# A change to a kernel

A Trainium2 kernel in raw Bass. Each change is traced through the code before it is run; then its result is given, and at the end why.

## The inputs

From the reference program:

~~~python
D_MODEL = 2048
BATCH = 1
SEQ = 256
DEPTH = 1
MIX_WIDTH = D_MODEL
ATT_WIDTH = MIX_WIDTH // 2
HGRN_WIDTH = MIX_WIDTH - ATT_WIDTH
HEAD_DIM = 128
N_ATT_HEADS = ATT_WIDTH // HEAD_DIM
N_KV_GROUPS = 2
HEADS_PER_GROUP = N_ATT_HEADS // N_KV_GROUPS
KV_WIDTH = N_KV_GROUPS * HEAD_DIM
CMP_BLOCK = 32
CMP_STRIDE = 16
SEL_BLOCK = 64
N_SEL = 16
WINDOW = 512
Q_BLOCK = 64
FORCE_BONUS = 1.0e4
ROPE_THETA = 10000.0
HGRN_HEAD_DIM = 128
N_HGRN_HEADS = HGRN_WIDTH // HGRN_HEAD_DIM
HGRN_CHUNK = 64
N_EXPERT_GROUPS = 4
EXPERTS_PER_GROUP = 8
N_EXPERTS = N_EXPERT_GROUPS * EXPERTS_PER_GROUP
EXPERT_TOP_K = 2
D_EXPERT = 512
IN_COLS = ATT_WIDTH + 6 * KV_WIDTH + 3 * N_ATT_HEADS + 4 * HGRN_WIDTH
EPS = 1e-6
kernel_name = 'hybrid_nsa_hgrn2_hmoe_block'
_drawn_inputs = setup_inputs
def setup_inputs(seed: int = 0) -> dict:
    key = jax.random.key(seed)
    ks = jax.random.split(key, 32)
    f32 = jnp.float32
    def nrm(k, shape, scale):
        return jax.random.normal(k, shape, f32) * scale
    L, D = DEPTH, D_MODEL
    offset = jax.random.randint(ks[2], (BATCH, 1), 0, 1024, dtype=jnp.int32)
    return {
        'x': nrm(ks[0], (BATCH, SEQ, D), 1.0),
        'c': nrm(ks[1], (BATCH, D), 1.0),
        'positions': offset + jnp.arange(SEQ, dtype=jnp.int32)[None, :],
        'w_ada': nrm(ks[3], (L, D, 6 * D), 0.5 * D ** -0.5),
        'b_ada': nrm(ks[4], (L, 6 * D), 0.02),
        'g_pre_mix': 1.0 + nrm(ks[5], (L, D), 0.05),
        'g_post_mix': 1.0 + nrm(ks[6], (L, D), 0.05),
        'g_pre_ffn': 1.0 + nrm(ks[7], (L, D), 0.05),
        'g_post_ffn': 1.0 + nrm(ks[8], (L, D), 0.05),
        'w_in': nrm(ks[9], (L, D, IN_COLS), D ** -0.5),
        'w_out': nrm(ks[10], (L, MIX_WIDTH, D), MIX_WIDTH ** -0.5),
        'cmp_pe_k': nrm(ks[11], (L, CMP_BLOCK, HEAD_DIM), 0.02),
        'cmp_w1_k': nrm(ks[12], (L, CMP_BLOCK * HEAD_DIM, HEAD_DIM), (CMP_BLOCK * HEAD_DIM) ** -0.5),
        'cmp_w2_k': nrm(ks[13], (L, HEAD_DIM, HEAD_DIM), HEAD_DIM ** -0.5),
        'cmp_pe_v': nrm(ks[14], (L, CMP_BLOCK, HEAD_DIM), 0.02),
        'cmp_w1_v': nrm(ks[15], (L, CMP_BLOCK * HEAD_DIM, HEAD_DIM), (CMP_BLOCK * HEAD_DIM) ** -0.5),
        'cmp_w2_v': nrm(ks[16], (L, HEAD_DIM, HEAD_DIM), HEAD_DIM ** -0.5),
        'hgrn_lb_logits': nrm(ks[17], (L + 1, HGRN_WIDTH), 0.5),
        'hgrn_g_norm': 1.0 + nrm(ks[18], (L, HGRN_WIDTH), 0.05),
        'w_group': nrm(ks[19], (L, D, N_EXPERT_GROUPS), D ** -0.5),
        'b_group': nrm(ks[20], (L, N_EXPERT_GROUPS), 0.01),
        'w_router': nrm(ks[21], (L, D, N_EXPERTS), D ** -0.5),
        'b_router': nrm(ks[22], (L, N_EXPERTS), 0.01),
        'w_gate': nrm(ks[23], (L, N_EXPERT_GROUPS, EXPERTS_PER_GROUP, D, D_EXPERT), D ** -0.5),
        'w_up': nrm(ks[24], (L, N_EXPERT_GROUPS, EXPERTS_PER_GROUP, D, D_EXPERT), D ** -0.5),
        'w_down': nrm(ks[25], (L, N_EXPERT_GROUPS, EXPERTS_PER_GROUP, D_EXPERT, D), D_EXPERT ** -0.5),
    }
def setup_inputs(seed=0):
    import zlib
    import numpy as np
    out = dict(_drawn_inputs(seed))
    spreads = {}
    factors = {'g_post_ffn': 3.885,
     'cmp_pe_k': 64.0,
     'cmp_pe_v': 8.0,
     'b_group': 3.158,
     'b_router': 6.414}
    for name, (base, spread) in spreads.items():
        noise = np.random.default_rng([zlib.crc32(name.encode()), seed]).standard_normal(out[name].shape)
        drawn = base * np.exp(spread * noise) if base else spread * noise
        out[name] = jnp.asarray(drawn.astype(out[name].dtype))
    for name, factor in factors.items():
        out[name] = (out[name] * factor).astype(out[name].dtype)
    return out
~~~

## The kernel

This version passes the check below. Parts that the changes do not touch are left out, as marked.

~~~python
from contextlib import ExitStack
import numpy as np
import concourse.bass as bass
from concourse import mybir
ALU = mybir.AluOpType
ACT = mybir.ActivationFunctionType
AX = mybir.AxisListType.X
F32 = mybir.dt.float32
I32 = mybir.dt.int32
U32 = mybir.dt.uint32
P = 128
D = 2048
S = 256
# ... lines 14 to 20 left out
BLK = 512
# ... lines 22 to 26 left out
CAP = 64
# ... lines 28 to 45 left out
SLOT_LOADS = [
# ... lines 47 to 52 left out
    [("first", q, 0) for q in (1, 3)] + [("HGb", 0), ("out", 0, 1), ("out", 3, 0)],
    [("first", q, 1) for q in (1, 3)] + ["w1k", ("HGb", 1), ("out", 1, 1), ("out", 3, 1)],
    [("first", q, 0) for q in (0, 2)],
    [("first", q, 1) for q in (0, 2)],
# ... lines 57 to 81 left out
    for tt in range(TT):
# ... lines 83 to 110 left out
        self.sem = sem
        self.n = 0
class Lane:
# ... lines 114 to 116 left out
        self.last = None
    def do(self, ins, sig=None):
        sig = sig or self.own
        ins.then_inc(sig.sem, 1)
        sig.n = sig.n + 1
        self.last = (sig, sig.n)
    def settle(self):
        sig, n = self.last
        self.eng.wait_ge(sig.sem, n)
def block_kernel(nc, a, out):
    late_sums = nc.dram_tensor("late_sums", [4 * KT, P], F32, kind="Internal").ap()
    late_rows = nc.dram_tensor("late_rows", [4 * KT, P], F32, kind="Internal").ap()
    with ExitStack() as ctx:
# ... lines 130 to 132 left out
        def sig(name):
            if name in STAGE_OF:
                stages, n = STAGE_OF[name]
                counted = sig(stages)
                assert counted.n == n - 1, name
                return counted
            if name not in sems:
                sems[name] = Signal(ctx.enter_context(nc.semaphore(name)))
            return sems[name]
        def wait(eng, name, n=1):
# ... lines 143 to 145 left out
        def inc(ins, name):
            counted = sig(name)
            ins.then_inc(counted.sem, 1)
            counted.n = counted.n + 1
        ring = sb("ring", [P, HB, 8, BLK])
        RX = sb("RX", [P, 4096])
        RH = sb("RH", [P, 4096])
        RT = sb("RT", [P, 32, 256])
        RN = sb("RN", [P, 5120])
# ... lines 155 to 166 left out
        aff = sb("aff", [P, 4, KT])
# ... lines 168 to 173 left out
        x_t = RX[:, :].rearrange("p (t d) -> p t d", t=TT)
# ... lines 175 to 202 left out
        acc, acc_new, blocks = slot4[:, 0:512], slot4[:, 512:1024], slot4[:, 1024:3072]
        late_sum = [wide[:, :], slot4[:, 1024:2048], wide[:, :], RT[:, THF:THF + 4, :].rearrange("p h t -> p (h t)")] \
            + 2 * [wide[:, :], RT[:, TKC:TKC + 4, :].rearrange("p h t -> p (h t)")]
        cpart, cmps = slot4[:, 3072:3328], slot4[:, 3328:3584]
        z = z[:, 0:2048]
        orec = RG[:, 0, :].rearrange("p (t c) -> p t c", t=TT)
        squares = RT[:, THF:THF + NH, :].rearrange("p h t -> p (h t)")
        y = RH[:, :].rearrange("p (t d) -> p t d", t=TT)
        x_stage = RT[:, THF:THF + NH, :].rearrange("p h t -> p (h t)")
        y_square, x2_square = RN[:, 3328:3328 + BLK], RN[:, 0:D]
        router_s = RN[:, 1024:1600].rearrange("p (k c) -> p k c", k=KT)
        router_a = RN[:, 2304:3328].rearrange("p (k c) -> p k c", k=KT)
        halves_T = RN[:, 3840:3968]
        bias_sum, bias40, bias_diag = RN[:, 3968:4004], RN[:, 4008:4048], RN[0:36, 4052:4088]
        x2T = RT[:, 0:KT, :]
        h2T = x2T
        ysum = RT[:, KT:2 * KT, :].rearrange("p a b -> p (a b)").rearrange("p (t d) -> p t d", t=TT)
        tokT = RN[:, 0:2048].rearrange("p (k s) -> p k s", k=KT)
        onehot = RN[:, 2048:2304].rearrange("p (t s) -> p t s", t=TT)
        hid = RN[:, 2304:2816]
        sil = RN[:, 2816:3328]
        hidT = RN[:, 3328:3584]
        ohw = RN[:, 3584:3840].rearrange("p (t s) -> p t s", t=TT)
        ohwT = RN[:, 3840:4096]
        rows = RG[:, 0, :]
        cw = part[:, 0:2 * NE].rearrange("p (t e) -> p t e", t=TT)
        sel_rstd = part[:, 2 * NE:4 * NE].rearrange("p (t e) -> p t e", t=TT)
        rstd2 = st[:, 40:42]
        blocks_of = lambda w: w.rearrange("p (k c) -> p k c", c=BLK)
        ODD = [blocks_of(RT[:, 0:KT, :].rearrange("p a b -> p (a b)")), blocks_of(RH[:, :])]
# ... lines 233 to 238 stand in the diff
        block = ctx.enter_context(nc.Block())
        def by_rows(w):
            return w.rearrange("p (b q) -> p b q", b=KB)
        def in_rows(w):
            return w.rearrange("p (q b) -> p b q", b=KB)
        def landed(eng, name):
            s, n = PLACE[name]
            eng.wait_ge(sig(f"landed{s}").sem, 16 * sum(TRANSFERS[s][0:n + 1]))
        def free(ins, name):
            ins.then_inc(sig(f"freed{PLACE[name][0]}").sem, 1)
        def used(eng, name):
            s, n = PLACE[name]
            eng.wait_ge(sig(f"freed{s}").sem, n + 1)
        def cols(w, c0, n=BLK):
            v = w.rearrange("(k p) c -> p k c", p=P)
            return [v[:, 0:8, bass.ds(c0, n)], v[:, 8:16, bass.ds(c0, n)]]
        def flat(name):
            s = PLACE[name][0]
            if s >= HB:
                return RT[:, 16 * (s - HB):16 * (s - HB) + 16, :].rearrange("p a b -> p (a b)")
            return ring[:, s, :, :].rearrange("p a b -> p (a b)")
        def rows_of(name, k, n):
            return flat(name)[:, 0:k * n].rearrange("p (k c) -> p k c", k=k)
        @block.sync
        def _(sp):
            def send(name, src):
                s, n = PLACE[name]
                if n:
                    sp.wait_ge(sig(f"freed{s}").sem, n)
                sp.dma_start(rows_of(name, src.shape[1], src.shape[2]), src).then_inc(sig(f"landed{s}").sem, 16)
# ... lines 269 to 284 left out
            def first(q, h):
                send(("first", q, h), win_k[:, 4 * q + 2 * h:4 * q + 2 * h + 2, HEAD_COL:HEAD_COL + HEAD_TILES * P])
# ... lines 287 to 297 left out
            for c in range(5):
# ... lines 299 to 301 left out
                for q, h in [(c, 0), (c, 1)] if c < 3 else [(3, c - 3)]:
                    first(q, h)
# ... lines 304 to 424 left out
            for name, n, tt, c0, c1 in (("out_ready", 1, 0, 0, 1024), ("out_ready", 2, 1, 0, 1024), ("pool_out", 1, 0, 1024, D),
                                        ("out_ready", 3, 1, 1024, 1536), ("out_ready", 4, 1, 1536, D)):
                sp.wait_ge(sig(name).sem, n)
                sp.dma_start(out[tt * P:(tt + 1) * P, c0:c1], x_t[:, tt, c0:c1]).then_inc(sig("stored").sem, 16)
            sp.wait_ge(sig("stored").sem, 80)
        @block.tensor
        def _(pe):
# ... lines 432 to 445 left out
            def first_mod(rs):
                for r in rs:
                    landed(pe, ("head", 0, r))
                    w = rows_of(("head", 0, r), 4, 2 * BLK)
                    for js, m in [(range(4), 0), (range(4), 1)] if r < 3 else [(range(2), 0), (range(2), 1), (range(2, 4), 0), (range(2, 4), 1)]:
                        if js[0] == 2:
                            wait(pe, "head_end", 32)
                        for j in js:
                            last = mm(bank[5 + m][32 * j:32 * j + 32, :], silc[:, 4 * r + j, :], w[:, j, m * BLK:(m + 1) * BLK],
                                      start=r == 0, stop=r == 3, skip_group_check=True)
                    free(last, ("head", 0, r))
            def constant_products(n, first_chunk=False):
                for _ in range(n):
                    mm(bank[0 if first_chunk else 7][:, S + 64:2 * S], ident, cst[:, C_UP:C_UP + 192], start=first_chunk, stop=True,
                       skip_group_check=True)
            def head_columns(c):
# ... lines 462 to 468 left out
                for j in range(2 * n):
                    last = mm(bank[7][:, S + 2 * k0 + j:S + 2 * k0 + j + 1], head_sums[c % 2][:, j * P:(j + 1) * P], ones[:, 0:1], start=c == 0, stop=True,
                              skip_group_check=True)
                last.then_inc(sig("column_sums").sem, 1)
            def late_row(w, out):
                pe.wait_ge(sig("part_ready").sem, 5 + w + 1)
                for j in range(4):
                    last = mm(out[32 * j:32 * j + 32, :], ones[:, 0:32], late_sum[w][:, j * S:(j + 1) * S], start=True, stop=True,
                              skip_group_check=True)
# ... lines 478 to 480 left out
            transpose_tokens("xn_ready", x_t, "x1")
# ... lines 482 to 489 left out
            for c in range(5):
                k0, nk = CHUNKS[c]
                for k in range(k0, k0 + nk):
# ... lines 493 to 497 left out
                    if k % 2 == 0:
                        landed(pe, ("first", q, h))
                    w = rows_of(("first", q, h), 2, HEAD_TILES * P)
# ... lines 501 to 503 left out
                    for n, t in enumerate(tiles):
# ... lines 505 to 507 left out
                        last = mm(half_, w[:, k % 2, t * P:(t + 1) * P], hT[:, k, :],
                                  start=k == 0 and (t == 0 or t % 2 == 1), stop=k == KT - 1, skip_group_check=True)
                        if k == KT - 1 and t == HEAD_TILES - 1:
                            last.then_inc(sig("forget_full").sem, 1)
                    if k % 2 == 1:
                        free(last, ("first", q, h))
            pe.wait_ge(sig("small_w_in").sem, 16)
            pe.wait_ge(sig("head_taken").sem, 2)
            for r in range(4):
                for j in range(4):
                    k = 4 * r + j
                    last = mm(bank[4][32 * j:32 * j + 32, 0:S], wg24[:, k, :], hT[:, k, :], start=r == 0, stop=r == 3,
                              skip_group_check=True)
# ... lines 521 to 531 left out
            def feature_steps(name, ks):
                for k in ks:
# ... lines 534 to 536 left out
                    for m in range(4):
                        last = mm(bank[PAIR[name][m // 2]][:, (m % 2) * S:(m % 2 + 1) * S], w[:, m * P:(m + 1) * P], hT[:, k, :],
                                  start=k == 0 and m % 2 == 0, stop=k == KT - 1, skip_group_check=True)
                    if k % 8 == 7:
                        free(last, (name, k // 8))
            def key_value_steps(name, ks):
                b, b2 = PAIR[name]
                for k in ks:
# ... lines 545 to 547 left out
                    for m in range(2):
                        mm(bank[b][:, m * S:(m + 1) * S], w[:, m * P:(m + 1) * P], hT[:, k, :],
                           start=k == 0 and m == 0, stop=k == KT - 1, skip_group_check=True)
                    for tt in range(TT):
                        last = mm(bank[b2][:, tt * S:(tt + 1) * S], hT[:, k, tt * P:(tt + 1) * P], w[:, 2 * P:4 * P],
                                  start=k == 0 and tt == 0, stop=k == KT - 1, skip_group_check=True)
# ... lines 554 to 572 left out
            def level(n):
# ... lines 574 to 588 left out
                elif s == 64:
                    for tt in range(TT):
                        for h in range(NH):
                            t0 = tt * P
                            last = mm(bank[5][64 * tt:64 * tt + 64, h * 64:(h + 1) * 64], zh[:, h, t0:t0 + 64], zh[:, h, t0 + 64:t0 + P],
                                      start=True, stop=True, skip_group_check=True)
                elif s == 32:
                    for h in range(NH):
                        for tt in range(TT):
                            for q in range(2):
                                t0 = tt * P + q * 64
                                last = mm(bank[3][64 * q:64 * q + 32, (tt * NH + h) * 32:(tt * NH + h + 1) * 32],
                                          zh[:, h, t0:t0 + 32], zh[:, h, t0 + 32:t0 + 64], start=True, stop=True,
                                          skip_group_check=True)
                else:
                    for h in range(NH):
                        for tt in range(TT):
                            for q in range(4):
# ... lines 607 to 609 left out
                                last = mm(bank[4 + n % 2][32 * q:32 * q + 32, (tt * NH + h) * 32:(tt * NH + h + 1) * 32],
                                          kk, qq, start=True, stop=True, skip_group_check=True)
# ... lines 612 to 646 left out
            for v, name in enumerate(("w1k", "w1v")):
# ... lines 648 to 650 left out
                for r in range(8):
                    for j in range(4):
                        q = 4 * r + j
                        last = mm(bank[3][32 * j:32 * j + 32, v * P:(v + 1) * P], blkv[:, q, :], rows_of(name, CMP_LEN, P)[:, q, :],
                                  start=r == 0, stop=r == 7, skip_group_check=True)
# ... lines 656 to 745 left out
                if h + 1 < NH:
                    scores(h + 1)
                if h == 0:
                    gate_steps(0, range(8, 11))
                    wait(pe, "pcT_copied")
                if h > 0:
                    if h == 4:
                        wait(pe, "oT_copied", h - 1)
                        late_row(4, bank[0][:, S:2 * S])
                    gate_steps(h // 2, range(11, KT) if h == 1 else low if h % 2 == 0 else high)
                    if h in (1, 4):
                        wait(pe, "rows_taken", 4 + h // 4)
                    values(h - 1)
                probs_T(h)
            values(NH - 1)
            def mixed(k):
                return RT[:, TQ + k, :] if k < NH else RT[:, THQ + k - NH, :]
            def out_steps(n, h, tts=(0, 1), ks=range(8)):
                landed(pe, ("out", n, h))
                for tt in tts:
                    for k in range(8 * h + ks[0], 8 * h + ks[-1] + 1):
                        if n == 0 and h == 0:
                            wait(pe, "oT_copied", k + 1)
                        last = mm(bank[OUT_BANKS[n][tt]][:, :], mixed(k)[:, tt * P:(tt + 1) * P],
                                  rows_of(("out", n, h), 8, BLK)[:, k % 8, :], start=k == 0, stop=k == KT - 1)
                    if tt == 0 and h == 1:
                        last.then_inc(sig("y_half").sem, 1)
                if 1 in tts and ks[-1] == 7:
                    free(last, ("out", n, h))
            def keep_clock(n, b=4):
                for _ in range(n):
# ... lines 777 to 784 stand in the diff
                    if tt == 1 and c == 0:
                        pe.wait_ge(sig("x2T_dve").sem, 1)
                    if tt == 1 and c == 1:
                        pe.wait_ge(sig("y_copied").sem, 7)
                    if tt == 1 and c == 2:
                        wait(pe, "rank_copied0")
                    if tt == 1 and c == 3:
                        pe.wait_ge(sig("x2T_act").sem, 3)
                    for j in range(4):
                        k = 4 * c + j
                        last = tr(bank[X2_BANKS[4 * tt + c]][:, j * P:(j + 1) * P], x_t[:, tt, k * P:(k + 1) * P], ident)
                    last.then_inc(sig("x2_T").sem, 1)
            def logits(tt, cs=range(4)):
                if cs[0] > 0:
                    pass
                elif tt == 0:
                    pe.wait_ge(sig("y_copied").sem, 6)
                else:
                    wait(pe, "logits_read", 1)
                for c in cs:
                    if c < 2:
                        wait(pe, "x2T_act", 2 * tt + c + 1)
                    else:
                        wait(pe, "x2T_dve", 2 * tt + c - 1)
                    for k in range(4 * c, 4 * c + 4):
                        half_ = 64 * (k % 2)
                        last = mm(bank[2][half_:half_ + 64, P + tt * P:2 * P + tt * P], router_a[:, k, :], x2T[:, k, tt * P:(tt + 1) * P],
                                  start=k < 2, stop=k >= KT - 2, skip_group_check=True)
                if cs[-1] == 3:
                    inc(last, f"logit_halves{tt}")
            def logits_summed(tt):
                wait(pe, f"halves_copied{tt}")
                inc(mm(bank[2][:, 64 * tt:64 * tt + 40], halves_T, cst[:, C_TWO:C_TWO + 40], start=True, stop=True,
                       skip_group_check=True), f"logits{tt}")
# ... lines 819 to 834 left out
            wait(pe, "recT_copied", 4)
            out_steps(0, 1)
            late_row(6, bank[7][:, 0:S])
            out_steps(1, 1)
            out_steps(2, 0)
            wait(pe, "rows_taken", 7)
            late_row(7, bank[7][:, 0:S])
            out_steps(3, 0, (0,))
            wait(pe, "rows_taken", 8)
            out_steps(3, 0, (1,))
            out_steps(2, 1, (0,))
            out_steps(3, 1, (0,))
            for k in range(8):
                out_steps(2, 1, (1,), (k,))
                if 3 <= k < 7:
                    x2_transposed(0, (k - 3,))
            wait(pe, "y_copied", 4)
            wait(pe, "router_folded")
            mm(bank[6][:, 0:36], ones[:, :], bias_sum, start=True, stop=False)
            inc(mm(bank[6][:, 0:36], ones[0:36, :], bias_diag, start=False, stop=True), "router_bias")
            out_steps(3, 1, (1,), (0,))
            logits(0, (0, 1))
            out_steps(3, 1, (1,), (1,))
            logits(0, (2, 3))
            out_steps(3, 1, (1,), (2,))
            logits_summed(0)
            out_steps(3, 1, (1,), (3, 4, 5, 6))
            wait(pe, "y_copied", 1)
            wait(pe, "chosen0")
            inc(mm(bank[3][:, 0:32], cst[:, C_UP:C_UP + P], sel[:, 0, :], start=True, stop=True), "ranks0")
# ... lines 865 to 886 stand in the diff
                elif not isinstance(n, int):
                    pe.wait_ge(sig("gathered_used").sem, (n - 1) * 4)
                for k in range(4 * m, 4 * m + 4):
                    for tt in range(TT):
                        last = mm(bank[GB[m % 3]][:, (k % 4) * P:(k % 4 + 1) * P], x_t[:, tt, k * P:(k + 1) * P],
# ... lines 892 to 900 stand in the diff
                if pieces[0] == 0:
                    pe.wait_ge(sig("ohwT_copied").sem, n)
                    pe.wait_ge(sig("rows_copied").sem, n * 4 + 2)
                for i in pieces:
                    if i >= 4:
                        pe.wait_ge(sig("scatter_added").sem, (n - 1) * 8 + (i - 3))
                    tt, c = i // 4, i % 4
                    mm(bank[4 + i % 4][:, :], ohwT[:, tt * P:(tt + 1) * P], rows[:, c * BLK:(c + 1) * BLK],
                       start=True, stop=True).then_inc(sig("scattered").sem, 1)
            def last_expert(p):
                e = 2 * p + 1
                for n in range(4):
                    w = ODD[n] if n < 2 else ring[:, n, :, :]
                    pe.wait_ge(sig(f"odd_landed{n}" if n < 2 else f"expert_landed{n}").sem, 16 * (p + 1 if n < 2 else e if n == 2 else e + 1))
                    for k in range(8 * (n // 2), 8 * (n // 2) + 8):
                        c = 64 * (k % 2)
                        last = mm(bank[4 * (n % 2)][c:c + 64, :], tokT[:, k, CAP:2 * CAP], w[:, k % 8, :],
                                  start=k < 2, stop=k >= KT - 2, skip_group_check=True)
                    last.then_inc(sig("expert_used").sem, 1)
                pe.wait_ge(sig("ohw").sem, p + 1)
                for tt in range(TT):
                    last = tr(bank[7][:, tt * P:(tt + 1) * P], ohw[:, tt, :], ident)
                last.then_inc(sig("ohwT").sem, 1)
                keep_clock(2, 5)
                pe.wait_ge(sig("hidden").sem, e + 1)
                for f in range(4):
                    last = tr(bank[1][:, f * P:(f + 1) * P], hid[:, f:4 * P:4], ident)
                last.then_inc(sig("hiddenT").sem, 1)
                keep_clock(3, 5)
                pe.wait_ge(sig("rows_copied").sem, e * 2 + 2)
                pe.wait_ge(sig("hiddenT_copied").sem, e + 1)
                for b, ks in ((0, (0, 1)), (1, (0, 1)), (0, (2, 3)), (1, (2, 3))):
                    for k in ks:
                        if b == 0 and k % 2 == 0:
                            pe.wait_ge(sig(f"expert_landed{4 + k // 2}").sem, e * 16 + 16)
                        wdn = ring[:, 4 + k // 2, :, :].rearrange("p (k a) b -> p k (a b)", k=2)[:, k % 2, :]
                        for n in (b, b + 2):
                            last = mm(bank[2 + b][64 * (n // 2):64 * (n // 2) + 64, :], hidT[:, k * CAP:(k + 1) * CAP],
                                      wdn[:, n * BLK:(n + 1) * BLK], start=k == 0, stop=k == 3, skip_group_check=True)
                    if ks[0] == 2:
                        last.then_inc(sig("expert_used").sem, 1)
            def last_scatter(n):
                pe.wait_ge(sig("ohwT_copied").sem, n)
                for i in range(8):
                    tt, c = i // 4, LAST_COLS[i % 4]
                    if i < 2:
                        pe.wait_ge(sig("last_rows").sem, i + 1)
                    if i == 2:
                        pe.wait_ge(sig("rows_copied").sem, n * 4 + 1)
                    if i >= 4:
                        pe.wait_ge(sig("scatter_added").sem, (n - 1) * 8 + (i - 3))
                    mm(bank[4 + i % 4][:, :], ohwT[:, tt * P:(tt + 1) * P], rows[:, c * BLK:(c + 1) * BLK],
                       start=True, stop=True).then_inc(sig("scattered").sem, 1)
            def pair(p, gather_next, scatter_last=True):
                for q in range(2):
                    e = p * 2 + q
                    if q == 1 and not gather_next:
                        pe.wait_ge(sig("scatter_added").sem, p * 8)
                        last_expert(p)
                        return
                    ahead = isinstance(p, int) and e == 1
                    first = isinstance(p, int) and e == 0
# ... lines 963 to 971 stand in the diff
                            wait(pe, "over_read")
                        if k % 8 == 0:
                            for s in range(2):
                                n = 2 * (k // 8) + s
                                if n == 2 and ahead:
                                    wait(pe, "ahead_landed", 16)
                                elif n == 2 and not first:
                                    pe.wait_ge(sig("expert_landed2").sem, e * 16)
                                elif n >= 2:
                                    pe.wait_ge(sig(f"expert_landed{n}").sem, e * 16 + 16)
                                elif q == 0:
                                    pe.wait_ge(sig(f"expert_landed{n}").sem, p * 16 + 16)
                                else:
                                    pe.wait_ge(sig(f"odd_landed{n}").sem, p * 16 + 16)
                        for s in range(2):
                            n = 2 * (k // 8) + s
                            w = AHEAD if ahead and n == 2 else ODD[n] if q == 1 and n < 2 else ring[:, n, :, :]
                            last = mm(bank[0][64 * s:64 * s + 64, :], tokT[:, k, q * CAP:(q + 1) * CAP],
                                      w[:, k % 8, :], start=k == 0, stop=k == KT - 1, skip_group_check=True)
                            if k % 8 == 7:
                                last.then_inc(sig("expert_used").sem, 1)
                    if q == 0 and scatter_last:
                        scatter(p, range(6))
                    if q == 1 and scatter_last:
                        pe.wait_ge(sig("scatter_added").sem, p * 8)
                    if q == 1:
                        pe.wait_ge(sig("onehot").sem, p + 2)
                        for m in range(3):
                            gather_part(p + 2, m)
                    if q == 1:
# ... lines 1002 to 1011 left out
                    if q == 1:
                        gather_part(p + 2, 3)
                    pe.wait_ge(sig("rows_copied").sem, e * 2 + 2)
                    pe.wait_ge(sig("hiddenT_copied").sem, e + 1)
                    for k in range(4):
# ... lines 1017 to 1019 left out
                        for n in (0, 2, 1, 3):
                            last = mm(bank[2 + n % 2][64 * (n // 2):64 * (n // 2) + 64, :], hidT[:, k * CAP:(k + 1) * CAP],
                                      wdn[:, n * BLK:(n + 1) * BLK], start=k == 0, stop=k == 3, skip_group_check=True)
# ... lines 1023 to 1030 left out
            with pe.If(over > 0):
                pe.wait_ge(sig("last_rows").sem, 2)
                pe.wait_ge(sig("rows_copied").sem, 2 * NE + 1)
                wait(pe, "gathered_used", 4 * (NE // 2))
                wait(pe, "scatter_added", 8 * (NE // 2 - 1))
                for tt in range(TT):
                    for c in range(4):
# ... lines 1038 to 1041 left out
                        for j in range(4):
                            k = 4 * c + j
                            last = tr(bank[2 + i % 2][:, j * P:(j + 1) * P], x_t[:, tt, k * P:(k + 1) * P], ident)
# ... lines 1045 to 1073 left out
        def _(act):
# ... lines 1075 to 1080 left out
            for tt in range(TT):
                act.dma_start(x_t[:, tt, :], a["x"][tt * P:(tt + 1) * P, :]).then_inc(sig(f"x_in{tt}").sem, 16)
# ... lines 1083 to 1087 left out
            for tt in range(TT):
                wait(act, f"x_in{tt}", 16)
                do(fn(RH[:, tt * D:(tt + 1) * D], x_t[:, tt, :], ACT.Square, accum_out=st[:, tt:tt + 1]), sig("x_squares"))
# ... lines 1091 to 1097 left out
            for c, (k0, nk) in enumerate(CHUNKS):
# ... lines 1099 to 1102 left out
                for k in range(k0 + nk // 2, k0 + nk):
                    do(fn(hT[:, k, :], hT[:, k, :], ACT.Identity, bias=aff[:, 1, k:k + 1], scale=aff[:, 0, k:k + 1]), sig("h_act"))
# ... lines 1105 to 1113 left out
            used(act, ("first", 3, 1))
# ... lines 1115 to 1238 left out
            for tt in range(TT):
                wait(act, f"x_again{tt}", 16)
                do(fn(by_rows(x_t[:, tt, :]), in_rows(x_stage), ACT.Copy), sig(f"x_permuted{tt}"))
# ... lines 1242 to 1257 left out
            def x2_squares(tt):
                wait(act, "x2_ready", 4 * tt + 4)
                wait(act, "router_folded")
                do(fn(x2_square, x_t[:, tt, :], ACT.Square, accum_out=st[:, 4 + tt:5 + tt]), sig(f"x2_squares{tt}"))
# ... lines 1262 to 1286 left out
            def expert_act(p, q, last=False):
# ... lines 1288 to 1309 left out
                for n in range(2):
                    ins = fn(rows[64 * q:64 * q + 64, n * 1024:n * 1024 + BLK], bank[2][64 * n:64 * n + 64, :], ACT.Copy)
                    if last:
                        ins.then_inc(sig("last_rows").sem, 1)
                if not last:
                    ins.then_inc(sig("rows_copied").sem, 1)
# ... lines 1316 to 1331 left out
            for i in range(8):
# ... lines 1333 to 1336 left out
                if i == 7:
                    act.wait_ge(sig("gained").sem, 4)
                    act.wait_ge(sig("first_rstd").sem, 1)
                    do(fn(x_t[:, 0, 1024:D], x_t[:, 0, 1024:D], ACT.Copy, scale=st[:, 8:9]), sig("first_scaled"))
# ... lines 1341 to 1344 left out
        def _(pool):
# ... lines 1346 to 1402 left out
            for n, row in ((2, 2 * KT), (3, KT)):
                src = late_rows[row:row + KT, :].rearrange("k c -> (k c)").rearrange("(p b) -> p b", b=KB)
                pool.dma_start(aff[:, n, :], src).then_inc(sig("aff2_in").sem, 16)
# ... lines 1406 to 1417 left out
            for i in range(6):
                pool.wait_ge(sig("scatter_added").sem, 8 * (NE // 2 - 1) + i + 1)
                c0 = LAST_COLS[i % 4] * BLK
                nc.gpsimd.tensor_tensor(x_t[:, i // 4, c0:c0 + BLK], ysum[:, i // 4, c0:c0 + BLK], RG[:, 1, c0:c0 + BLK], ALU.mult)\
                    .then_inc(sig("gained").sem, 1)
            pool.wait_ge(sig("first_scaled").sem, 1)
            for c0 in (1024, 1536):
                ins = nc.gpsimd.tensor_tensor(x_t[:, 0, c0:c0 + BLK], x_t[:, 0, c0:c0 + BLK], y[:, 0, c0:c0 + BLK], ALU.add)
            ins.then_inc(sig("pool_out").sem, 1)
        @block.vector
        def _(dve):
# ... lines 1429 to 1431 left out
            ts, tt_op, stt = v.tensor_scalar, v.tensor_tensor, v.scalar_tensor_tensor
            def step(ins, name=None):
                do(ins, sig(name) if name else None)
# ... lines 1435 to 1437 left out
            def head_piece(q, r):
# ... lines 1439 to 1444 left out
                for k in range(4):
# ... lines 1446 to 1448 left out
                    if r == 0 and k == 0:
                        ins = ts(acc_q, w[:, k, :], c, None, ALU.mult)
                    else:
                        ins = stt(acc_q, w[:, k, :], c, acc_q, ALU.mult, ALU.add)
                    if k < 3:
                        step(ins)
                    else:
                        free(ins, ("head", q, r))
# ... lines 1457 to 1459 left out
            def wide_quarter(n):
# ... lines 1461 to 1468 left out
                for k in range(4):
                    c = silv[:, 4 * r + k:4 * r + k + 1]
                    if r == 0 and k == 0:
                        ins = ts(acc_w, w[:, k, :], c, None, ALU.mult)
                    else:
                        ins = stt(acc_w, w[:, k, :], c, acc_w, ALU.mult, ALU.add)
                    if k < 3:
                        step(ins)
                    else:
                        free(ins, ("ada", n))
# ... lines 1479 to 1482 left out
            def first_affine(q):
# ... lines 1484 to 1487 left out
                do(tt_op(aff[:, 1, k], mod[:, k], bada[:, k], ALU.add))
                step(tt_op(aff[:, 0, k], mod[:, k2], bada[:, k2], ALU.add))
                step(stt(aff[:, 0, k], aff[:, 0, k], 1.0, vec[:, 0, V_GPRE1 + k0:V_GPRE1 + k0 + nk], ALU.add, ALU.mult), f"aff1_{q}")
                for kk in range(k0, k0 + nk // 2):
                    do(ts(hT[:, kk, :], hT[:, kk, :], aff[:, 0, kk:kk + 1], aff[:, 1, kk:kk + 1], ALU.mult, ALU.add), sig("h_dve"))
# ... lines 1493 to 1495 left out
            step(ts(angf, angf, cst[:, C_INVF:C_INVF + 1], None, ALU.mult))
            for dst, quarter, shift in ((sin_angle, 0.0, 0.0), (cos_angle, 0.25, float(np.pi / 2))):
                step(ts(turns, angf, float(1.0 / (2 * np.pi)), quarter, ALU.mult, ALU.add))
# ... lines 1499 to 1503 left out
                step(ts(dst, dst, shift, PI_SAFE, ALU.add, ALU.min))
                step(ts(dst, dst, -PI_SAFE, None, ALU.max), "angles" if quarter else None)
            wait(dve, "x_squares", 2)
            step(ts(st[:, 2:4], st[:, 0:2], 1.0 / D, EPS, ALU.mult, ALU.add), "x_var")
            wait(dve, "x_sd")
            step(v.reciprocal(st[:, 6:8], st[:, 4:6]))
            for tt in range(TT):
                do(ts(x_t[:, tt, :], x_t[:, tt, :], st[:, 6 + tt:7 + tt], None, ALU.mult), sig("xn_ready") if tt else None)
# ... lines 1512 to 1536 left out
            step(ts(lb1, lb, -1.0, 1.0, ALU.mult, ALU.add))
# ... lines 1538 to 1540 left out
            for h in range(NH):
                if h % 2 == 0:
                    wait(dve, "head_taken", h // 2 + 1)
                do(ts(fT[:, h, :], fT[:, h, :], lb1[:, h:h + 1], lb[:, h:h + 1], ALU.mult, ALU.add))
            settle()
            step(ts(kT[:, :, :], fT, -1.0, 1.0, ALU.mult, ALU.add), "forget_ready")
# ... lines 1547 to 1558 left out
            def spans(n):
# ... lines 1560 to 1565 left out
                else:
                    used(dve, ("first", 3, 1))
# ... lines 1568 to 1607 left out
            used(dve, ("first", 3, 0))
# ... lines 1609 to 1673 left out
            step(ts(st[:, 48:64], st[:, 48:64], 1e-30, None, ALU.max))
# ... lines 1675 to 1684 left out
            def maxima(h):
# ... lines 1686 to 1698 left out
                step(ts(st[:, s0:s0 + 4], st[:, s0:s0 + 4], SCALE, None, ALU.mult), "maxima")
# ... lines 1700 to 1702 left out
            for h in range(NH):
# ... lines 1704 to 1708 left out
                for br in range(2):
                    for tt in range(TT):
                        c0, n = (0, P) if tt == 0 else (P, 2 * P)
                        w = probs[:, h % 2, br, c0:c0 + n]
                        do(ts(w, w, st[:, s0 + 8 + 2 * br + tt:s0 + 9 + 2 * br + tt], None, ALU.mult), sig("probs") if tt else None)
# ... lines 1714 to 1719 left out
            step(ts(st[:, 0:16], st[:, 0:16], 1.0 / HD, EPS, ALU.mult, ALU.add), "rec_var")
# ... lines 1721 to 1759 left out
            do(tt_op(router_s, wrt[:, :, 0:36], over_columns(aff[:, 3, :], 36), ALU.mult))
            step(v.memset(router_a, 0.0))
            do(tt_op(router_a[:, :, 0:NGRP], wrt[:, :, 0:NGRP], over_columns(aff[:, 2, :], NGRP), ALU.mult))
            do(tt_op(router_a[:, :, 8:40], wrt[:, :, NGRP:36], over_columns(aff[:, 2, :], NE), ALU.mult))
            do(ts(bias_diag, ident[0:36, 0:36], brt[:, 0:1], None, ALU.mult))
            step(v.reduce_sum(bias_sum, router_s.rearrange("p k c -> p c k"), AX), "router_folded")
            def first_norm(tt):
                wait(dve, "y_squares", 6 + 2 * tt)
                step(v.reduce_sum(st[:, 2 + tt:3 + tt], st[:, 20 + 4 * tt:24 + 4 * tt], AX))
                step(ts(st[:, 2 + tt:3 + tt], st[:, 2 + tt:3 + tt], 1.0 / D, EPS, ALU.mult, ALU.add), f"y_var{tt}")
# ... lines 1770 to 1774 left out
                for c in range(4):
                    w = slice(c * BLK, (c + 1) * BLK)
                    do(stt(x_t[:, tt, w], y[:, tt, w], st[:, 2 + tt:3 + tt], x_t[:, tt, w], ALU.mult, ALU.add), sig("x2_ready"))
            def second_norm(tt):
                wait(dve, f"x2_squares{tt}")
                step(ts(st[:, 4 + tt:5 + tt], st[:, 4 + tt:5 + tt], 1.0 / D, EPS, ALU.mult, ALU.add), f"x2_var{tt}")
# ... lines 1781 to 1797 left out
            def route(tt):
# ... lines 1799 to 1806 left out
                step(ts(here, iota[:, 0:NGRP], num[:, 0:1], None, ALU.is_equal))
# ... lines 1808 to 1814 left out
                step(ts(oh[:, tt, 0, :], iota[:, 0:NE], num[:, 1:2], None, ALU.is_equal))
                step(stt(sel[:, tt, :], iota[:, 0:NE], num[:, 2:3], oh[:, tt, 0, :], ALU.is_equal, ALU.add), f"chosen{tt}")
                do(ts(sel_rstd[:, tt, :], sel[:, tt, :], rstd2[:, tt:tt + 1], None, ALU.mult))
                do(ts(oh[:, tt, 1, :], iota[:, 0:NE], num[:, 2:3], None, ALU.is_equal))
                do(ts(rt[:, 216 + tt:217 + tt], tg[:, 0:1], -1.0, None, ALU.mult))
                step(tt_op(rt[:, 220 + tt:221 + tt], te[:, 1:2], te[:, 0:1], ALU.subtract), "group_shift" if tt else None)
            gain_y(2, 0)
            gain_y(3, 0)
            first_norm(0)
            x2T_copies(0)
            second_norm(0)
            gain_y(2, 1)
            wait(dve, "router_bias")
            do(v.tensor_copy(bias40[:, 0:NGRP], bank[6][:, 0:NGRP]))
            do(v.memset(bias40[:, NGRP:8], -3.0e38))
            step(v.tensor_copy(bias40[:, 8:40], bank[6][:, NGRP:36]), "bias_copied")
            halves_copied(0)
            route(0)
            def onehot_tile(n, tt):
                for q in range(2):
                    e = (n - 1) * 2 + q
                    last = ts(onehot[:, tt, q * CAP:(q + 1) * CAP], iota, rank[:, tt, bass.ds(e, 1)], sel_rstd[:, tt, bass.ds(e, 1)],
                              ALU.is_equal, ALU.mult)
                return last
            wait(dve, "ranks0")
            step(v.tensor_copy(rank[:, 0, :], bank[3][:, 0:32]), "rank_copied0")
            do(onehot_tile(1, 0), sig("onehot0"))
            first_norm(1)
            x2T_copies(1)
            second_norm(1)
            halves_copied(1)
            route(1)
            wait(dve, "ranks1")
            step(v.tensor_copy(rank[:, 1, :], bank[3][:, 32:64]))
            onehot_tile(1, 1).then_inc(sig("onehot").sem, 1)
            def onehot_pair(n):
                dve.wait_ge(sig("gathered").sem, (n - 1) * 4)
# ... lines 1852 to 1865 stand in the diff
            step(v.reciprocal(rt[:, 222:224], rt[:, 222:224]))
            step(tt_op(wk[:, :, 0], rt[:, 218:220], rt[:, 222:224], ALU.mult))
            step(tt_op(wk[:, :, 1], wk[:, :, 0], rt[:, 220:222], ALU.mult))
# ... lines 1869 to 1875 stand in the diff
            step(stt(cwo[:, :, :], rank[:, :, :], float(CAP), cw, ALU.is_ge, ALU.mult))
            def weighted_onehot(n):
                if not isinstance(n, int) or n > 1:
                    dve.wait_ge(sig("ohwT").sem, n - 1)
                for tt in range(TT):
                    for q in range(2):
                        e = (n - 1) * 2 + q
                        ins = ts(ohw[:, tt, q * CAP:(q + 1) * CAP], iota, rank[:, tt, bass.ds(e, 1)], cw[:, tt, bass.ds(e, 1)],
                                 ALU.is_equal, ALU.mult)
                ins.then_inc(sig("ohw").sem, 1)
            def add_scattered(n, first=False):
                for i in range(8):
                    dve.wait_ge(sig("scattered").sem, (n - 1) * 8 + (i + 1))
                    w = ysum[:, i // 4, (i % 4) * BLK:(i % 4 + 1) * BLK]
                    ins = v.tensor_copy(w, bank[4 + i % 4][:, :]) if first else tt_op(w, w, bank[4 + i % 4][:, :], ALU.add)
                    ins.then_inc(sig("scatter_added").sem, 1)
            def pair(p, gather_next, scatter_last=True, first=False):
                for q in range(2):
                    e = p * 2 + q
                    if q == 0:
                        weighted_onehot(p + 1)
                    if q == 1 and gather_next:
                        onehot_pair(p + 2)
                    if q == 1 and not gather_next:
                        dve.wait_ge(sig("expert_used").sem, e * HB + 2)
                        for tt in range(TT):
                            do(v.tensor_copy(in_rows(y[:, tt, :]), by_rows(x_t[:, tt, :])))
                        settle()
                    if q == 1 and not gather_next:
                        dve.wait_ge(sig("gate_half").sem, 1)
                        tt_op(hid[0:64, :], bank[0][0:64, :], sil[0:64, :], ALU.add).then_inc(sig("gate_sum").sem, 1)
# ... lines 1907 to 1916 left out
                    if q == 0 and scatter_last:
                        add_scattered(p, first)
                    if q == 1 and gather_next:
                        tokens(p + 2)
                    dve.wait_ge(sig("expert_used").sem, e * HB + 6)
                    for n in range(2):
                        ins = v.tensor_copy(rows[64 * q:64 * q + 64, n * 1024 + BLK:(n + 1) * 1024], bank[3][64 * n:64 * n + 64, :])
                    ins.then_inc(sig("rows_copied").sem, 1)
# ... lines 1925 to 1930 left out
            pair(1, True, first=True)
# ... lines 1932 to 1935 left out
            with dve.If(over > 0):
                for tt in range(TT):
                    ts(x_t[:, tt, :], x_t[:, tt, :], rstd2[:, tt:tt + 1], None, ALU.mult).then_inc(sig("dense_x").sem, 1)
                for i in range(8):
                    wait(dve, "dense_xT", i + 1)
                    for j in range(4):
                        k = 4 * (i % 4) + j
                        ins = ts(h2T[:, k, (i // 4) * P:(i // 4 + 1) * P], bank[2 + i % 2][:, j * P:(j + 1) * P],
                                 aff[:, 2, k:k + 1], aff[:, 3, k:k + 1], ALU.mult, ALU.add)
                    ins.then_inc(sig("dense_x_copied").sem, 1)
                with dve.Fori(0, NE) as e:
                    for tt in range(TT):
# ... lines 1948 to 1954 left out
                        for n in range(4):
                            w = ysum[:, tt, n * BLK:(n + 1) * BLK]
                            ins = tt_op(w, w, bank[4 + n][:, :], ALU.add)
                        ins.then_inc(sig("dense_added").sem, 1)
# ... lines 1959 to 1962 left out
            def last_var(tt):
                dve.wait_ge(sig("ysum_squares").sem, 4 * tt + 4)
                step(v.reduce_sum(st[:, 8 + tt:9 + tt], st[:, 20 + 4 * tt:24 + 4 * tt], AX))
                step(ts(st[:, 8 + tt:9 + tt], st[:, 8 + tt:9 + tt], 1.0 / D, EPS, ALU.mult, ALU.add), f"ysum_var{tt}")
# ... lines 1967 to 1969 left out
            def last_sum(tt, c0, c1):
                do(stt(x_t[:, tt, c0:c1], x_t[:, tt, c0:c1], st[:, 8 + tt:9 + tt], y[:, tt, c0:c1], ALU.mult, ALU.add), sig("out_ready"))
# ... lines 1972 to 1982 left out
            do(tt_op(x_t[:, 1, BLK:2 * BLK], ysum[:, 1, BLK:2 * BLK], RG[:, 1, BLK:2 * BLK], ALU.mult))
# ... lines 1984 to 1987 left out
            do(tt_op(x_t[:, 1, 3 * BLK:D], ysum[:, 1, 3 * BLK:D], RG[:, 1, 3 * BLK:D], ALU.mult))
# ... lines 1989 to 2027 left out
~~~

## The check

Each version is built for the chip and then run in the instruction-level simulator with its race detector on. The run must end, and the outputs must be finite and agree with the reference within bounds. A version can fail by a data race, a semaphore race, a deadlock, NaN or inf, wrong values, a read of memory that it has not written, or a refusal by the build. The simulator fills memory that was never written with NaN and refuses most reads of bytes that still belong to an earlier tile.

## Change 1, to the kernel above

~~~diff
--- before.py
+++ after.py
@@ -233,6 +233,7 @@
         AHEAD = blocks_of(RT[:, KT:2 * KT, :].rearrange("p a b -> p (a b)"))
         dhid, dsil, dhidT = hid, sil, RN[:, 0:512]
         GB = [4, 5, 6]
+        FIRST_GB = [4, 5, 6, 7]
         posi = RG[:, 0, 3 * S:4 * S].bitcast(I32)
         sin_angle, cos_angle = RG[:, 0, 4 * S:5 * S], RG[:, 0, 5 * S:6 * S]
         bank = [ctx.enter_context(nc.psum_tensor(f"bank{i}", [P, BLK], F32)) for i in range(8)]
@@ -777,8 +778,6 @@
                     mm(bank[b][:, 0:P], ident, cst[:, C_UP:C_UP + P], start=True, stop=True)
             def x2_transposed(tt, cs=range(4)):
                 for c in cs:
-                    if tt == 1 and c in (1, 2):
-                        keep_clock(1, 7)
                     wait(pe, "x2_ready", 4 * tt + c + 1)
                     if tt == 0 and c == 3:
                         pe.wait_ge(sig("x2T_act").sem, 1)
@@ -865,22 +864,22 @@
             out_steps(3, 1, (1,), (7,))
             wait(pe, "onehot0")
             wait(pe, "bias_copied")
-            for m in range(3):
+            for m in range(4):
                 for k in range(4 * m, 4 * m + 4):
-                    mm(bank[GB[m]][:, (k % 4) * P:(k % 4 + 1) * P], x_t[:, 0, k * P:(k + 1) * P], onehot[:, 0, :],
+                    mm(bank[FIRST_GB[m]][:, (k % 4) * P:(k % 4 + 1) * P], x_t[:, 0, k * P:(k + 1) * P], onehot[:, 0, :],
                        start=k % 4 == 0, stop=False, skip_group_check=True)
             x2_transposed(1, (0, 1, 2))
             logits(1, (0,))
             x2_transposed(1, (3,))
             logits(1, (1, 2, 3))
-            keep_clock(3, 7)
+            keep_clock(3, 1)
             logits_summed(1)
-            keep_clock(12, 7)
+            keep_clock(12, 1)
             wait(pe, "chosen1")
             mm(bank[3][:, 32:64], ones[:, :], sel[:, 0, :], start=True, stop=False)
             last = mm(bank[3][:, 32:64], cst[:, C_UP:C_UP + P], sel[:, 1, :], start=False, stop=True)
             inc(last, "ranks1")
-            keep_clock(8, 7)
+            keep_clock(8, 1)
             def gather_part(n, m):
                 if m >= 3:
                     pe.wait_ge(sig("gathered_used").sem, (n - 1) * 4 + 1)
@@ -892,9 +891,9 @@
                                   onehot[:, tt, :], start=tt == 0, stop=tt == TT - 1)
                 last.then_inc(sig("gathered").sem, 1)
             pe.wait_ge(sig("onehot").sem, 1)
-            for m in range(3):
+            for m in range(4):
                 for k in range(4 * m, 4 * m + 4):
-                    last = mm(bank[GB[m]][:, (k % 4) * P:(k % 4 + 1) * P], x_t[:, 1, k * P:(k + 1) * P], onehot[:, 1, :],
+                    last = mm(bank[FIRST_GB[m]][:, (k % 4) * P:(k % 4 + 1) * P], x_t[:, 1, k * P:(k + 1) * P], onehot[:, 1, :],
                               start=False, stop=True, skip_group_check=True)
                 last.then_inc(sig("gathered").sem, 1)
             def scatter(n, pieces=range(8)):
@@ -963,9 +962,8 @@
                     for k in range(KT):
                         if q == 0 and k % 4 == 0:
                             pe.wait_ge(sig("gathered_used").sem, p * 4 + (k // 4 + 1))
-                        if k == 4 and first:
-                            gather_part(1, 3)
                         if k == 12 and first:
+                            pe.wait_ge(sig("gathered_used").sem, 4)
                             wait(pe, "over_counted")
                             inc(mm(bank[7][:, 192:193], ones[:, :], rt[:, 200:201], start=True, stop=True), "over_sum")
                         if k == 0 and ahead:
@@ -1852,14 +1850,14 @@
                 for tt in range(TT):
                     last = onehot_tile(n, tt)
                 last.then_inc(sig("onehot").sem, 1)
-            def tokens(n, ms=range(4)):
+            def tokens(n, ms=range(4), banks=(4, 5, 6, 4)):
                 for m in ms:
                     dve.wait_ge(sig("gathered").sem, (n - 1) * 4 + (m + 1))
                     for k in range(4 * m, 4 * m + 4):
-                        ins = ts(tokT[:, k, :], bank[GB[m % 3]][:, (k % 4) * P:(k % 4 + 1) * P], aff[:, 2, k:k + 1], aff[:, 3, k:k + 1],
+                        ins = ts(tokT[:, k, :], bank[banks[m]][:, (k % 4) * P:(k % 4 + 1) * P], aff[:, 2, k:k + 1], aff[:, 3, k:k + 1],
                                  ALU.mult, ALU.add)
                     ins.then_inc(sig("gathered_used").sem, 1)
-            tokens(1, range(3))
+            tokens(1, range(4), FIRST_GB)
             wait(dve, "route_exp")
             step(v.reciprocal(rt[:, 218:220], rt[:, 218:220]))
             step(ts(rt[:, 222:224], rt[:, 220:222], 1.0, None, ALU.add))
@@ -1869,7 +1867,6 @@
             over_rt = rt[:, 0:64].rearrange("p (t e) -> p t e", t=TT)
             step(stt(over_rt, rank[:, :, :], float(CAP), sel[:, :, :], ALU.is_ge, ALU.mult))
             step(v.reduce_sum(rt[:, 200:201], rt[:, 0:64], AX), "over_counted")
-            tokens(1, range(3, 4))
             for tt in range(TT):
                 step(ts(cw[:, tt, :], oh[:, tt, 0, :], wk[:, tt, 0:1], None, ALU.mult))
                 step(stt(cw[:, tt, :], oh[:, tt, 1, :], wk[:, tt, 1:2], cw[:, tt, :], ALU.mult, ALU.add))
~~~

### Trace

**Step 1. The hunks, in order.**
- Hunk 1 adds `FIRST_GB = [4, 5, 6, 7]`, PSUM banks for the first gather.
- Hunk 2 drops `keep_clock(1, 7)` from `x2_transposed` (tt 1, c 1 and 2).
- Hunk 3 widens the token-tile-0 gather to m = 0..3, so m = 3 now opens bank 7. The three later `keep_clock` calls move from bank 7 to bank 1.
- Hunk 4 widens the token-tile-1 half to m = 3 and raises `gathered` a fourth time there.
- Hunk 5 removes `gather_part(1, 3)` at k = 4 and adds a `gathered_used` ≥ 4 wait before `over_sum` at k = 12.
- Hunk 6 gives `tokens` a `banks` argument and calls it for all four m with `FIRST_GB`.
- Hunk 7 removes the later `tokens(1, range(3, 4))`.

**Step 2. Hunk 1 and the counts of `gathered` and `gathered_used`.** PE raises `gathered` once per m, giving 1, 2, 3, 4. DVE's `tokens(1, range(4), FIRST_GB)` waits for (1-1)*4 + m + 1 = 1..4 and raises `gathered_used` to 1..4. Formerly `gather_part(1, 3)` supplied the fourth, after waiting for `gathered_used` ≥ 1. The totals agree, so `onehot_pair(2)`, which waits for `gathered` ≥ 4, is still met.

**Step 3. Could DVE and PE wait on each other?** DVE's fourth token wait needs the fourth `gathered`, which PE issues right after `onehot` ≥ 1. That `onehot` increment comes from `onehot_tile(1, 1)`, ahead of `tokens` on DVE. `over_counted` comes after `tokens` on DVE, and PE asks for it only at k = 12. There is no cycle.

**Step 4. The default banks.** `banks=(4, 5, 6, 4)` equals `GB[m % 3]` for m = 0, 1, 2, 3, so the later calls `tokens(p + 2)` read what `gather_part` writes. Indexing is within range in both uses.

**Step 5. Accumulation in the split gather.** For m = 3, k = 12 has k % 4 == 0 and so start=True; k = 13..15 use start=False on disjoint 128-column ranges. As the Trainium skill's PSUM page describes, the first clears the whole bank's written bits and the others overwrite, then tile 1 adds. Nothing may start another group in bank 7 meanwhile. The old filler `keep_clock(…, 7)` has start=True and would clear those bits, but every such call between the halves has moved to bank 1 or gone. The arithmetic holds on that side.

**Step 6. Bank 1 as the filler's target.** Might a transposed x2 tile still be unread there? `logits(1, (1, 2, 3))` precedes `keep_clock(3, 1)` and waits for `x2T_act` ≥ 4 and `x2T_dve` ≥ 3 and 4, with `logits(1, (0,))` at `x2T_act` ≥ 3. All four tile-1 copies have therefore been made. The y blocks feed `x2_ready` 5 to 8, on which the transposes waited. Later uses of bank 1 such as `tr(bank[1]...)` are PE writes in program order, so the filler does no damage.

**Step 7. What bank 7 holds when the first half of the gather reaches it.** The preceding PE lines are:
`wait(pe, "rows_taken", 7)`, `late_row(7, bank[7][:, 0:S])`, `out_steps(3, 0, (0,))`, `wait(pe, "rows_taken", 8)`, `out_steps(3, 0, (1,))`.
Tile 0 of block 3 goes ahead of the `rows_taken` 8 wait and tile 1 is held behind it. The row that this wait protects is in bank 7. The definition of `OUT_BANKS` is left out, but this ordering identifies `OUT_BANKS[3][1]` as bank 7: no other product between the two is being protected. Its accumulation runs through `out_steps(3, 1, (1,), (0,))` and onward to `out_steps(3, 1, (1,), (7,))`, the last line before the gather.

**Step 8. Who has to read that block, and is the gather ordered after it?** The finished projection must be evacuated into tile 1 of `y`. Its k = 15 matmul is issued only at `out_steps(3, 1, (1,), (7,))`, so evacuation cannot begin before that. PE then executes `wait(pe, "onehot0")` and `wait(pe, "bias_copied")`, 12 matmuls into banks 4, 5, 6, and then the new start=True matmul at k = 12 into bank 7.

**Step 9. Could `onehot0` imply the evacuation?** DVE reaches `onehot0` after `gain_y(2, 1)`, `route(0)` and `ranks0`. PE issues `ranks0` before `out_steps(3, 1, (1,), (7,))`, so DVE can set `onehot0` while that last slice is still running. `bias_copied` is earlier still. DVE's printed program before `onehot0` has no wait on the end of block (3, 1). `first_norm(1)`, with `y_squares` ≥ 8, comes only after it. Neither wait orders the copy.

**Step 10. Does another PE wait cover it?** The printed `y_copied` waits before the gather are 4, 6 and 1; 7 appears inside `x2_transposed(1)`, after the gather. The old bank 7 filler first ran at tt = 1, c = 1, following c = 0's `wait(pe, "x2_ready", 5)`. `x2_ready` 5 needs all y squares of tile 1 and the filled `y` of tile 1, hence the evacuation of bank 7. That explains why the old filler was safe there and why the old early gather stopped at bank 6. The new write precedes that wait.

**Step 11. Consequence.** A TensorE write into bank 7, all four quadrants, is unordered against the reader of block (3, 1). The PSUM page says two engines on one bank and quadrant at once collide, and that hardware does not arbitrate. If the reader is late, it would also read gather values instead of y.

**Step 12. The remaining places.** `over_sum` writes bank 7 column 192 with start=True after `gathered_used` ≥ 4, so the tokens were read. `last_scatter` and `ohwT` users of bank 7 come later. Removing `gather_part(1, 3)` takes its `gathered_used` ≥ 1 wait, which concerned reuse of bank 4 and is no longer needed. For k = 12, the loop's own wait already asks for 1*4 + 4 = 8 if p = 1, while `pair` for p = 1 follows `gather_part(2, …)` lines that are partly left out; `q == 0` with literal p = 1 takes e = 2 rather than 0, so the naming of `first` suggests p = 0 on PE, where the wait is 4. That agrees with the added line.

**Step 13. Weighing.** Counts, bank choices for later pairs and accumulation are consistent. The fault met first is the m = 3 early gather into bank 7 with no wait for evacuation of the just-finished out block. The inference about `OUT_BANKS` rests on the `rows_taken` 8 placement. The forecast is a data race on PSUM bank 7, seen before any wrong output.

Verdict before the run: it fails with a data race (chance of passing: 12 in 100).

### Result

The version failed with a data race.

~~~text
PsumBankConflict: PSUM bank conflict (core 0): PE WRITE(bank7) and the earlier Activation READ(bank7) both use PSUM bank 7, partitions 0-31, and nothing orders them: the earlier instruction is Activation instruction #189 and engine PE is only synchronized with Activation instructions through #188.
Prior Instruction I-3959 : ACT Activation wait:S[freed5]>=6 out=[dt.float32@RN_set+3328:[[5120, 128], [1, 512]], dt.float32@st_set+27:[[64, 128], [1, 1]]] in=[dt.float32@bank7_set:[[512, 128], [1, 512]], 0, 1, 0] func=ActivationFunctionType.Square  update:S[y_squares]++1
Current Instruction I-2732 :  PE Matmult out=[dt.float32@bank7_set:[[512, 128], [1, 128]]] in=[dt.float32@RN_set+2048:[[5120, 128], [1, 128]], dt.float32@RX_set+1536:[[4096, 128], [1, 128]]] start_tensor_calc=True stop_tensor_calc=False tile_size=(128, 128) tile_position=(0, 0) 
~~~

## Trying a fix

Step 11's fault, by steps 7 to 10: matmul I-2732 opens the k = 12 group in bank 7 from `RX+1536`. The unordered reader is ACT #189, the Square into `st+27`, column 24 + 3, tile 1's block 3; PE knows only #188.

~~~diff
--- before.py
+++ after.py
@@ -865,5 +865,5 @@
             wait(pe, "onehot0")
             wait(pe, "bias_copied")
-            for m in range(4):
+            for m in range(3):
                 for k in range(4 * m, 4 * m + 4):
                     mm(bank[FIRST_GB[m]][:, (k % 4) * P:(k % 4 + 1) * P], x_t[:, 0, k * P:(k + 1) * P], onehot[:, 0, :],
@@ -872,4 +872,7 @@
             logits(1, (0,))
             x2_transposed(1, (3,))
+            for k in range(12, KT):
+                mm(bank[FIRST_GB[3]][:, (k % 4) * P:(k % 4 + 1) * P], x_t[:, 0, k * P:(k + 1) * P], onehot[:, 0, :],
+                   start=k % 4 == 0, stop=False, skip_group_check=True)
             logits(1, (1, 2, 3))
             keep_clock(3, 1)
~~~

The bank 7 half now follows `x2_ready` 8, behind `first_norm(1)`, its `y_squares` wait and the use of `y[:, 1, 1536:]`. It still precedes tile 1's half, and the later fillers use bank 1, so accumulation holds. Counts are unchanged. The left-out `X2_BANKS` could name bank 7, but the old fillers there and the printed waits make that unlikely. A hidden fault around bank 1 or the earlier `tokens` call remains a small risk. Chance of passing: 88 in 100.

The patched version passed the check.

The pass confirms that holding the bank 7 half behind `x2_ready` 8 cures the fault; the patched version was not run on a chip. `x2_ready` 5 would already have sufficed, but PE meets the later waits anyway. What is given up is the early place of four matmuls: they now come after the tile-1 transposes in PE's program. The forecast guessed at the left-out `X2_BANKS`; the pass bears out its result, not which banks it names.

## Why change 1 failed

By the Trainium skill's PSUM page, accesses by two engines to one bank and quadrant must be ordered. Before the change, PE put nothing in bank 7 between the end of that out block and `x2_ready` ≥ 5, which DVE raises only after `y_squares` ≥ 8. A chip can be harmed: by that page hardware does not arbitrate, and colliding reads return wrong data. That overlap was not run on one.

The trace in hindsight. The forecast was right. Steps 7 to 10 decided it, and they hold: bank 7 has the last out block, `onehot0` does not imply that its reader is done, and the wait for `x2_ready` 5 comes after the new write.

Step 7 inferred bank 7 from the `rows_taken` 8 wait because `OUT_BANKS` is left out; the message confirms it. The trace left the reader's engine open; the reader that the message names is ACT's Square, which writes its squares to `RN` and their sum to `st`, not to `y`. The lines that fill `y` from bank 7 are left out, and the message says nothing of that read.

Step 5 did not check the tile-1 transposes, whose `X2_BANKS` is unprinted. Step 6 rests on left-out copies, and step 12 guesses p = 0 from left-out calls. The failing run does not settle these points. The patched version keeps all three later fillers in bank 1 and passed, so its run found no fault in steps 6 and 12. It opens bank 7 for the gather only after the tile-1 transposes, so it does not test whether a transpose between the two halves would have disturbed bank 7.

To carry over. When a TensorE write to a PSUM bank is added or moved earlier, find the earlier accesses by other engines to the same bank and quadrants, and check that what PE has waited for before the first new matmul implies that they have finished; a wait further down that protected the bank's former user does not count.
